# A change to a kernel

A Trainium2 kernel in raw Bass. Each change is traced through the code before it is run; then its result is given, and at the end why.

## The inputs

From the reference program:

~~~python
D_MODEL = 2048
BATCH = 1
SEQ = 256
DEPTH = 1
GRID_W = 64
CTX_LEN = 256
EPS = 1e-6
N_BRANCH = 3
N_MOD = 6
N_HEADS = 16
N_KV_HEADS = 4
HEAD_DIM = 128
GROUP = N_HEADS // N_KV_HEADS
ROPE_PAIRS = HEAD_DIM // 4
ROPE_THETA = 10000.0
Q_BLOCK = 128
Q_WIDTH = N_HEADS * HEAD_DIM
KV_WIDTH = N_KV_HEADS * HEAD_DIM
LRU_WIDTH = D_MODEL
LRU_BLOCKS = 16
LRU_BLOCK = LRU_WIDTH // LRU_BLOCKS
LRU_CONV = 4
LRU_C = 8.0
SC_WIDTH = D_MODEL
SC_CONV = 3
PEER_HEADS = 8
PEER_NKEYS = 128
PEER_EXPERTS = PEER_NKEYS * PEER_NKEYS
PEER_QDIM = 256
PEER_TOPK = 16
PEER_BLOCK = 64
IN_SPLITS = (Q_WIDTH, KV_WIDTH, KV_WIDTH, LRU_WIDTH, LRU_WIDTH, SC_WIDTH, SC_WIDTH, SC_WIDTH, N_BRANCH * D_MODEL)
IN_WIDTH = Q_WIDTH + 2 * KV_WIDTH + 2 * LRU_WIDTH + 3 * SC_WIDTH + N_BRANCH * D_MODEL
kernel_name = 'hybrid_dit_gqa_rglru_shortconv_peer'
~~~

The reference program's inputs, by name, type and shape:

~~~text
x: float32 [1, 256, 2048]
c: float32 [1, 2048]
ctx: float32 [1, 256, 2048]
c_ctx: float32 [2048]
w_mod: float32 [1, 2048, 12288]
b_mod: float32 [1, 12288]
norm_mix: float32 [1, 2048]
norm_ffn: float32 [1, 2048]
w_in: float32 [1, 2048, 19456]
q_norm: float32 [1, 128]
k_norm: float32 [1, 128]
lru_conv_w: float32 [1, 4, 2048]
lru_conv_b: float32 [1, 2048]
lru_wa: float32 [1, 2, 16, 128, 128]
lru_ba: float32 [1, 2, 2048]
lru_wx: float32 [1, 2, 16, 128, 128]
lru_bx: float32 [1, 2, 2048]
lru_lambda: float32 [1, 2, 2048]
sc_conv_w: float32 [1, 3, 2048]
sc_conv_b: float32 [1, 2048]
w_o_attn: float32 [1, 2048, 2048]
w_o_lru: float32 [1, 2048, 2048]
w_o_sc: float32 [1, 2048, 2048]
w_out: float32 [1, 2048, 2048]
peer_wq: float32 [1, 2048, 2048]
peer_k1: float32 [1, 8, 128, 128]
peer_k2: float32 [1, 8, 128, 128]
peer_u: float32 [1, 16384, 2048]
peer_v: float32 [1, 16384, 2048]
~~~

## The kernel

This version passes the check below. Parts that the changes do not touch are left out, as marked.

~~~python
import numpy as np
import concourse.bass as bass
from concourse import mybir
from contextlib import ExitStack
F32 = mybir.dt.float32
F32R = mybir.dt.float32r
U32 = mybir.dt.uint32
ALU = mybir.AluOpType
ACT = mybir.ActivationFunctionType
AX = mybir.AxisListType
P = 128
D = 2048
KT = D // P
T = 256
CW = 256
WIDE = 512
NW = D // WIDE
HK = KT // 2
NCH = D // CW
HEADS, KVH, HD = 16, 4, 128
GRID_W = 64
ROPE_PAIRS = HD // 4
EPS = 1e-6
LRU_TAPS, SC_TAPS = 4, 3
PH, NKEYS, TOPK = 8, 128, 16
EXPERTS = NKEYS * NKEYS
RING = 4
PIECE = HK // 2
SPLITS = 4
# ... lines 30 to 34 left out
MOD_H = 2 * 2 * NCH
LRU0 = MOD_H
# ... lines 37 to 55 left out
class Steps:
    def __init__(self, sem, names, primed=False):
        self.sem, self.names, self.ahead, self.next = sem, list(names), len(names) if primed else 0, 0
        assert len(set(self.names)) == len(self.names)
    def inc(self, name):
        assert self.names[self.next % len(self.names)] == name, (name, self.names[self.next % len(self.names)])
        self.next += 1
        return self.sem, 1
    def at(self, i, name):
        return self.sem, i * len(self.names) + (self.ahead + self.names.index(name) + 1)
ARENA = 212800
def build(nc, a_stream, a_params, a_consts, a_x, a_ctx, a_gates, a_crow, a_wmod, a_bmod, a_gffn, a_keys, a_u, a_v, out):
    ctx = ExitStack()
    with ctx:
# ... lines 70 to 72 left out
        def sem(name):
            return ctx.enter_context(nc.semaphore(name))
        OFF = -(-nc.sbuf_base // 32) * 32
        ctx.enter_context(nc.sbuf_tensor("arena", [P, ARENA // 4 + 8], F32))
        def sb(name, offset, shape, dt=F32):
            size = int(np.prod(shape[1:])) * 4
            assert offset % 32 == 0 and offset + size <= ARENA, (name, offset, size)
            return nc.alloc_sbuf_tensor_at(name, shape, dt, offset=OFF + offset)
        HB = HK * CW * 4
        W = [sb(f"w{s}", s * HB, [P, HK, CW]) for s in range(RING)]
        R_SPLIT = RING * HB
        PB = PIECE * CW * 4
        wh = [sb(f"wh{i}", R_SPLIT + i * PB, [P, PIECE, CW], F32R) for i in range(SPLITS)]
        wl = [sb(f"wl{i}", R_SPLIT + (SPLITS + i) * PB, [P, PIECE, CW], F32R) for i in range(SPLITS)]
# ... lines 87 to 90 left out
        hc, hx = [[both[:, w, i, :, :] for i in (0, 1)] for w in (0, 1)]
        R_BR = 131072
        br = pair("br", R_BR)
        R_Y = 163840
        y = sb("y", R_Y, [P, 2, D])
# ... lines 96 to 99 left out
        R_D = R_C + 1312 + CCW * 4
        ones = sb("ones", R_D, [P, P])
        sT = sb("sT", R_D + 512, [P, KT, 2])
        mcol = sb("mcol", R_D + 640, [P, 2 * KT, 2])
        cof = sb("cof", R_D + 896, [P, 2, 2 * KT])
        tiny = sb("tiny", R_D + 1152, [P, 2])
        def pc(name, i=0, n=1):
            return par[:, PCOLS[name][0] + i:PCOLS[name][0] + i + n]
        ident = con[:, 0:P]
        rotm = con[:, P:2 * P]
        cosT = con[:, 2 * P:2 * P + T]
        sinT = con[:, 2 * P + T:2 * P + 2 * T]
# ... lines 112 to 123 stand in the diff
        ub = sb("ub", o, [P, 2, 2 * T]); o += 4096
        tt_ = sb("tt", o, [P, 2, 2 * T]); o += 4096
        aa = sb("aa", o, [P, 2, 2 * T]); o += 4096
        sq = sb("sq", o, [P, 2, 2 * T]); o += 4096
        iu = sb("iu", o, [P, 2, 2 * T]); o += 4096
        hf = sb("hf", o, [P, 2 * T]); o += 2048
        hb = sb("hb", o, [P, 2 * T]); o += 2048
# ... lines 131 to 156 left out
        st = sb("st", R_D + 3264, [P, 8, 4])
# ... lines 158 to 167 left out
        NU, NV = 4, 8
        U = [sb(f"u{i}", R_HX + 16384 + 8192 * i, [P, D]) for i in range(NU)]
        V = [sb(f"v{i}", at, [P, D]) for i, at in enumerate(
# ... lines 171 to 204 left out
        ps = ctx.enter_context(nc.psum_tensor("ps", [P, 8, 2 * T], F32))
        arrived = [sem(f"arrived{s}") for s in range(RING)]
        piece_used = sem("piece_used")
        hi_done, lo_done = sem("hi_done"), sem("lo_done")
        apart_count = [sem("apart_dve"), sem("apart_pool")]
        par_in, xs_in = sem("par_in"), sem("xs_in")
        wg_in, x2_in, m_in = sem("wg_in"), sem("x2_in"), sem("m_in")
        mr_in = [sem(f"mr_in{i}") for i in range(NM)]
        products_done, m2_in = sem("products_done"), sem("m2_in")
        crow_in, brow_in, m_stored = sem("crow_in"), sem("brow_in"), sem("m_stored")
        rows_in = sem("rows_in")
# ... lines 216 to 232 stand in the diff
                   [f"{w}{b}" for w in ("r0_", "i0_", "r1_", "i1_", "t0_", "t1_", "e0_", "e1_", "sq")] + ([] if b else ["gs"])], primed=True)
        VT = Steps(sem("dve_taps"), [f"tap{b}{k}" for b in (0, 1) for k in range(4)], primed=True)
        VL = Steps(sem("dve_lru"), [w for b in (0, 1) for w in [f"{w}{b}" for w in ("iu", "rc", "n1", "n2")] + ([] if b else ["gp", "gx"])
                   + [f"{w}{b}" for w in ("a", "dq", "dr", "sf", "sc", "sx", "hs")] + ([] if b else ["gl"])
                   + [f"{w}{b}" for w in ("ly", "bh", "bl")]], primed=True)
        VZ = Steps(sem("dve_pad"), ["lru", "sc"])
        AO = [Steps(sem(f"act_out{b}"), ["sg"], primed=True) for b in range(3)]
        VO = [Steps(sem(f"dve_out{b}"), ["z"] + ["ya"] * (b > 0), primed=True) for b in range(3)]
# ... lines 241 to 243 left out
        AC = Steps(sem("act_silu"), ["sig"])
# ... lines 245 to 249 left out
        AK = Steps(sem("act_kv"), [f"{w}{h}" for h in range(KVH) for w in ("sq", "rt")])
        PK = Steps(sem("pe_kv"), [f"{w}{h}" for h in range(KVH) for w in ("ss", "rot")])
        SB = (4, 5, 2)
        units = [(c, hh, qt) for c in (0, 1) for hh in (0, 1) for qt in (0, 1)]
        def of_half(name, units_, c):
            return [f"{name}{c}{hh}{qt}" for hh, qt in (divmod(n, 2) for n in units_)]
        PN = Steps(sem("pe_qnorm"), ["ss", "rot"], primed=True)
        AN = Steps(sem("act_qnorm"), ["sq", "rt"], primed=True)
        VN = Steps(sem("dve_qnorm"), ["rc", "qn", "t1", "t2", "qr"], primed=True)
# ... lines 259 to 261 left out
        AQ = Steps(sem("act_q"), [w for c in (0, 1) for w in
                   of_half("ex", (0, 1, 2), c) + of_half("pt", (0,), c) + of_half("ex", (3,), c) + of_half("pt", (1, 2, 3), c)], primed=True)
        two_steps = lambda a, b, n, c: of_half(a, (n,), c) + of_half(b, (n,), c)
        VQ = Steps(sem("dve_q"), [w for c in (0, 1) for w in
                   two_steps("mx", "nm", 0, c) + two_steps("mx", "nm", 1, c) + two_steps("rs", "pn", 0, c)
                   + two_steps("mx", "nm", 2, c) + two_steps("rs", "pn", 1, c) + two_steps("mx", "nm", 3, c)
                   + two_steps("rs", "pn", 2, c) + [f"av{c}0", f"al{c}0"] + two_steps("rs", "pn", 3, c) + [f"av{c}1", f"al{c}1"]],
                   primed=True)
        staged = sem("staged")
        AS = Steps(sem("act_sc"), ["cg0", "cg1"], primed=True)
        VS = Steps(sem("dve_sc"), [w for i in (0, 1) for w in [f"cu{i}"] + [f"k{k}{b}_{i}" for k in range(SC_TAPS) for b in (0, 1)] + [f"{w}{i}" for w in ("bg", "bh", "bl")]], primed=True)
        VW = Steps(sem("dve_wout"), [f"{w}{c}{t}" for c in (0, 1) for t in (0, 1) for w in ("m", "a")], primed=True)
        VF = Steps(sem("dve_ffn"), ["g1", "rc0"] + [f"{w}{t}{half}" for half in (0, 1) for t in (0, 1) for w in ("hm", "ha")] + ["acc0"])
        AF = Steps(sem("act_ffn"), ["ss0", "ss1", "rt"] + [f"hT{k}" for k in range(KT)])
        PF = Steps(sem("pe_ffn"), [f"hT{k}" for k in range(KT)])
        PR = Steps(sem("pe_route"), ["s0", "s1"])
        AR = Steps(sem("act_queries"), ["q"])
        AX_ = Steps(sem("act_gates"), ["ex0", "ex1"])
        top = [f"{w}{s}" for s in (0, 1) for w in ("ma", "ia", "mr", "mb", "ib")]
        VR = Steps(sem("dve_route"), [w + f"_{t}" for t in (0, 1) for w in top + ["cand", "ma2", "ia2", "mr2", "mb2", "ib2",
                   "fi", "nm", "hi", "lo", "fp", "o1", "p1", "e1", "o2", "p2", "e2", "idx", "rg", "gt"]])
        AG = Steps(sem("act_gelu"), ["sg0", "sg1"])
        AE = Steps(sem("act_experts"), [f"dg{t}{k}" for t in (0, 1) for k in range(TOPK)], primed=True)
        VE = Steps(sem("dve_experts"), [w for t in (0, 1) for w in [f"d{t}{k}" for k in range(TOPK)]
                   + [f"{w}{t}" for w in ("g1", "g2", "g3", "g4", "w")]], primed=True)
# ... lines 287 to 293 stand in the diff
        def apart(engine):
            engine.sem_inc(apart_count[engine is nc.gpsimd], 1)
        @block.sync
        def _(sp):
            for s in range(RING):
                sp.dma_start(W[s][:, :, :], a_stream[s].rearrange("p (k n) -> p k n", n=CW)).then_inc(arrived[s], 16)
            def load(i, s):
                sp.dma_start(W[s][:, :, :], a_stream[bass.ds(i * RING + s, 1), :, :].rearrange("o p (k n) -> (o p) k n", n=CW))\
                    .then_inc(arrived[s], 16)
            def by_pe(i0, i1):
                with sp.Fori(i0, i1) as i:
# ... lines 305 to 311 stand in the diff
                    load(i, s)
            by_pe(WQ0 // RING + 1, HALVES // RING)
            for t in (0, 1):
                sp.wait_ge(*VX.at(0, f"o{t}"))
                sp.dma_start(out[t], acc[:, t, :]).then_inc(stored, 16)
            sp.wait_ge(stored, 32)
        @block.tensor
        def _(pe):
            for st_ in PRIMED_P:
                pe.sem_inc(st_.sem, st_.ahead)
            mm = nc.tensor.matmul
            def pieces(first, turn, per, p0, n):
                for p in range(p0, p0 + n):
                    pe.wait_ge(lo_done, turn * per + 2 * (first - LRU0) + p + 1)
                    yield (p - p0) * PIECE, wh[p % SPLITS], wl[p % SPLITS]
            def proj(first, turn, p0, outs, moving, per=8, part=range(4)):
                for p in part:
                    (k0, hi, lo), = pieces(first, turn, per, p0 + p, 1)
                    for kk in range(PIECE):
                        k = p * PIECE + kk
                        started = set()
                        for blk in (0, 1):
                            cols = slice(blk * P, (blk + 1) * P)
                            for w, parts in ((hi, (0, 1)), (lo, (0,))):
                                for i, src in enumerate(moving):
                                    bank, c0 = outs(blk, i)
                                    for part_ in parts:
                                        last = mm(ps[:, bank, c0:c0 + T], w[:, kk, cols], src[part_][:, k, :],
                                                  start=(k == 0 and bank not in started), stop=(k == KT - 1), skip_group_check=True)
                                        started.add(bank)
                    last.then_inc(piece_used, 1)
            def proj_both(first, turn, p0, banks, per=8, part=range(4)):
                for p in part:
                    (k0, hi, lo), = pieces(first, turn, per, p0 + p, 1)
                    for kk in range(PIECE):
                        k = p * PIECE + kk
                        for blk in (0, 1):
                            cols = slice(blk * P, (blk + 1) * P)
                            for n, (w, part_) in enumerate(((hi, 0), (hi, 1), (lo, 0))):
                                last = mm(ps[:, banks + blk, :].rearrange("p (s t) -> p s t", s=2), w[:, kk, cols], both[:, :, part_, k, :],
                                          start=(k == 0 and n == 0), stop=(k == KT - 1 and n == 2), skip_group_check=True)
                    last.then_inc(piece_used, 1)
            def tokens(first, turn, per, p0, outs, still):
                for p in range(4):
                    (k0, hi, lo), = pieces(first, turn, per, p0 + p, 1)
                    for kk in range(PIECE):
                        k = p * PIECE + kk
                        for t, (src, tile) in enumerate(still):
                            out_, first_in_bank = outs(t)
                            cols = slice(tile * P, (tile + 1) * P)
                            mm(out_, src[0][:, k, cols], hi[:, kk, :], start=(k == 0 and first_in_bank), stop=False, skip_group_check=True)
                            mm(out_, src[0][:, k, cols], lo[:, kk, :], start=False, stop=False, skip_group_check=True)
                            last = mm(out_, src[1][:, k, cols], hi[:, kk, :], start=False, stop=(k == KT - 1), skip_group_check=True)
                    last.then_inc(piece_used, 1)
            def wide(first, turn, per, p0, bank, src, part=range(8)):
                for p in part:
                    (k0, hi, lo), = pieces(first, turn, per, p0 + p, 1)
                    hi, lo = (x[:, :, :].rearrange("p (k a) n -> p k (a n)", a=2) for x in (hi, lo))
                    for kk in (0, 1):
                        k = 2 * p + kk
                        for t in (0, 1):
                            rows = slice(t * P, (t + 1) * P)
                            mm(ps[:, bank + t, :], src[0][:, k, rows], hi[:, kk, :], start=(k == 0), stop=False)
# ... lines 375 to 410 stand in the diff
                    pe.wait_ge(*(AL.at(j, "e1_0") if b else AL.at(j - 1, "e1_1")))
                    pe.wait_ge(*(VL.at(j, "iu0") if b else VL.at(j - 1, "iu1")))
                    for d in (0, 1):
                        for w in (0, 1):
                            mm(ps[:, 3 + 2 * w + d, :], wg[:, b, 2 * d + w, :], ub[:, b, :], start=True, stop=True)\
                                .then_inc(*PL.inc(f"g{b}{d}{'ri'[w]}"))
                pe.wait_ge(*VL.at(j - 1, "gl"))
                proj(LRU0, j, 4, lambda blk, i: (2, blk * T), (hx,))
                pe.wait_ge(wg_in, j * 16 + 16)
                gate_products(0)
                if more:
                    pe.wait_ge(*AD.at(j, "pad1"))
                    proj_both(LRU0, j, 8, 0)
                gate_products(1)
            with pe.Fori(0, NCH - 1) as j:
                lru_turn(j, True)
            lru_turn(NCH - 1, False)
            def out_turn(n, h0, j, between=None):
                pe.wait_ge(*AO[n].at(j - 1, "sg"))
                wide(h0, j, 16, 0, 0, hx)
                if between is not None:
                    between(j)
                if n == 0:
                    pe.wait_ge(*VL.at(NCH - 1, "bl1"))
                elif n == 1:
                    pe.wait_ge(*VQ.at(KVH - 1, "al11"))
                else:
                    pe.wait_ge(*VS.at(NCH // 2 - 1, "bl1"))
                pe.wait_ge(*VO[n].at(j - 1, "z"))
# ... lines 440 to 443 left out
            def turned_y(j):
                pe.wait_ge(*VO[2].at(j, "ya"))
                if j:
                    pe.wait_ge(*YL.at(j - 1, "l1"))
                for kk in range(4):
                    for t in (0, 1):
                        last = nc.tensor.transpose(ps[:, 4 + kk // 2, (kk % 2 * 2 + t) * P:(kk % 2 * 2 + t + 1) * P],
# ... lines 451 to 493 left out
            def attention_turn(g, more):
                for c in (0, 1):
# ... lines 496 to 503 left out
                    def turned(m):
# ... lines 505 to 508 left out
                        for kt in range(4):
                            last = nc.tensor.transpose(ps[:, 6, kt * P:(kt + 1) * P], pr[:, n % 3, kt * P:(kt + 1) * P], ident)
                        last.then_inc(*PQ.inc(f"t{c}{hh}{qt}"))
                    def weighted(hh):
# ... lines 513 to 515 left out
                        for kt in range(4):
                            last = mm(ps[:, 7, 0:T], vS[:, kt, :], pT[:, hh, kt, :], start=(kt == 0), stop=(kt == 3))
# ... lines 518 to 579 left out
            for k in range(KT):
# ... lines 581 to 584 left out
                for t in (0, 1):
                    last = nc.tensor.transpose(ps[:, 4 + k % 4, t * P:(t + 1) * P], hN[:, t, k * P:(k + 1) * P], ident)
                last.then_inc(*PF.inc(f"hT{k}"))
            pe.wait_ge(*AF.at(0, f"hT{KT - 1}"))
            def route(turn, slot0):
                for q in (0, 1):
                    s = slot0 + q
                    pe.wait_ge(arrived[s], turn * 16 + 16 * (WQ0 // RING + 1))
                    for kk in range(HK):
                        k = q * HK + kk
                        for blk in (0, 1):
                            last = mm(ps[:, 4, blk * T:(blk + 1) * T], W[s][:, kk, blk * P:(blk + 1) * P], hT[:, k, :],
                                      start=(k == 0 and blk == 0), stop=(k == KT - 1), skip_group_check=True)
                    last.then_inc(piece_used, 2)
            def scores(h, first=False):
# ... lines 600 to 603 left out
                for t in (0, 1):
                    for s in (0, 1):
                        last = mm(ps[:, 5 + t, s * NKEYS:(s + 1) * NKEYS], qT[:, s, t * P:(t + 1) * P], keys[:, s, :],
                                  start=(s == 0), stop=True, skip_group_check=True)
                    last.then_inc(*PR.inc(f"s{t}"))
            def experts(h, *tiles):
                for t in tiles:
                    for k in range(TOPK):
# ... lines 612 to 614 left out
                        if k == 0:
                            pe.wait_ge(*(VA.at(h, "ac0") if t else VA.at(h - 1, "ac1")))
                        for b in range(4):
                            last = mm(ps[:, b, :], dg[:, k % 4, :], V[n % NV][:, b * 512:(b + 1) * 512],
                                      start=(k == 0), stop=(k == TOPK - 1))
                        last.then_inc(*PE_.inc(f"v{t}{k}"))
# ... lines 621 to 624 left out
            with pe.Fori(0, PH // 2 - 1) as i:
# ... lines 626 to 633 left out
        def _(act):
            for st_ in PRIMED_A:
                act.sem_inc(st_.sem, st_.ahead)
            fn = nc.scalar.activation
            act.dma_start(par[:, :], a_params).then_inc(par_in, 16)
            act.dma_start(con[:, :], a_consts).then_inc(par_in, 16)
            act.dma_start(xs[:, 0:2, :], a_ctx.rearrange("(t p) d -> p t d", p=P)).then_inc(xs_in, 16)
# ... lines 641 to 667 stand in the diff
            split(LRU0, 0, 0, 5)
            split(LRU0, 0, 0, 6)
            def pads(j, used):
                act.wait_ge(piece_used, used)
                for b in (0, 1):
                    act.wait_ge(*VT.at(j - 1, f"tap{b}3"))
                    fn(pad[:, b, :, LRU_TAPS // 2:LRU_TAPS // 2 + T], ps[:, b, :].rearrange("p (s t) -> p s t", s=2), ACT.Copy)\
                        .then_inc(*AD.inc(f"pad{b}"))
            pads(0, 2 * LRU0 + 4)
            split(LRU0, 0, 0, 7)
            def lru_turn(j, more):
                def gate_work(b):
                    for d in (0, 1):
                        for w, name in enumerate(("ba", "bx")):
                            act.wait_ge(*PL.at(j, f"g{b}{d}{'ri'[w]}"))
                            fn(ps[:, 3 + 2 * w + d, :], ps[:, 3 + 2 * w + d, :], ACT.Sigmoid,
                               bias=par[:, bass.ds(j * 2 + (PCOLS[name][0] + d * KT + b), 1)]).then_inc(*AL.inc(f"{'ri'[w]}{d}_{b}"))
                    act.wait_ge(*(VL.at(j, "sx0") if b else VL.at(j - 1, "sx1")))
                    act.wait_ge(*AL.at(j, f"i1_{b}"))
                    for d in (0, 1):
                        fn(tt_[:, d, :], ps[:, 3 + d, :], ACT.Tanh, scale=cof[:, 0, bass.ds(j * 2 + (d * KT + b), 1)])\
# ... lines 689 to 693 left out
                    fn(sq[:, :, :], tt_[:, :, :], ACT.Sqrt, scale=4.0, bias=tiny[:, 0:1]).then_inc(*AL.inc(f"sq{b}"))
                for p in (8, 9, 10):
                    split(LRU0, j, 8, p)
                act.wait_ge(piece_used, j * 8 + (2 * LRU0 + 8))
                act.wait_ge(*VL.at(j - 1, "gl"))
                fn(gp[:, :], ps[:, 2, :], ACT.Square).then_inc(*AL.inc("gq"))
                split(LRU0, j, 8, 11)
                gate_work(0)
                act.wait_ge(*VL.at(j, "gx"))
                fn(gp[:, :], gp[:, :], ACT.Sigmoid, scale=GELU_S).then_inc(*AL.inc("gs"))
# ... lines 704 to 892 left out
            def gates(h, t):
                act.wait_ge(*VR.at(h, f"nm_{t}"))
                fn(gate[:, t, :], ts_[:, :], ACT.Exp, bias=tn[:, 0:1], accum_out=tn[:, 1:2]).then_inc(*AX_.inc(f"ex{t}"))
            def gelus(h, t):
                act.wait_ge(*VE.at(h, f"g3{t}"))
                fn(gw[:, :], gs[:, :], ACT.Sigmoid, scale=GELU_S).then_inc(*AG.inc(f"sg{t}"))
            def diagonals(h, t, routed=None):
                act.wait_ge(*VE.at(h, f"w{t}"))
                for k in range(TOPK):
                    n = t * TOPK + k
                    act.wait_ge(*(PE_.at(h, "v%d%d" % divmod(n - 4, TOPK)) if n >= 4 else PE_.at(h - 1, f"v1{TOPK - 4 + k}")))
                    fn(dg[:, k % 4, :], ident, ACT.Copy, scale=wt[:, t, k:k + 1]).then_inc(*AE.inc(f"dg{t}{k}"))
                    if k == 11 and routed is not None:
                        gates(routed, t)
            def turn(h, more=True, queries_too=True):
# ... lines 908 to 911 left out
                if not more:
                    act.wait_ge(*VE.at(h, "g31"))
# ... lines 914 to 923 left out
            with act.Fori(0, PH - 2) as h:
# ... lines 925 to 928 left out
        def _(dve):
            for st_ in PRIMED_V:
                dve.sem_inc(st_.sem, st_.ahead)
            tt, tsc, stt = nc.vector.tensor_tensor, nc.vector.tensor_scalar, nc.vector.scalar_tensor_tensor
            nc.vector.memset(ones[:, :], 1.0).then_inc(*V0_.inc("ones"))
            nc.vector.memset(tiny[:, 0:1], TINY).then_inc(*V0_.inc("tiny"))
# ... lines 935 to 951 stand in the diff
            tt(lm[1][:, :], lm[0][:, :], lam, ALU.max).then_inc(*V0_.inc("abs"))
            dve.wait_ge(*A0.at(0, "ez"))
            tsc(lm[3][:, :], lm[2][:, :], 2.0, None, ALU.add).then_inc(*V0_.inc("z2"))
            dve.wait_ge(*V0_.at(0, "z2"))
            nc.vector.reciprocal(lm[3][:, :], lm[3][:, :]).then_inc(*V0_.inc("rz"))
            dve.wait_ge(*V0_.at(0, "rz"))
            tt(lm[2][:, :], lm[2][:, :], lm[3][:, :], ALU.mult).then_inc(*V0_.inc("s"))
            dve.wait_ge(*V0_.at(0, "s"))
            tt(lm[3][:, :], lm[2][:, :], lm[2][:, :], ALU.mult).then_inc(*V0_.inc("s2"))
            dve.wait_ge(*V0_.at(0, "s2"))
            tsc(lm[4][:, :], lm[3][:, :], 1.0 / 17, None, ALU.mult).then_inc(*V0_.inc("q0"))
            for i in range(1, 8):
                dve.wait_ge(*V0_.at(0, f"q{i - 1}"))
                stt(lm[4][:, :], lm[4][:, :], 1.0 / (17 - 2 * i), lm[3][:, :], ALU.add, ALU.mult).then_inc(*V0_.inc(f"q{i}"))
            dve.wait_ge(*V0_.at(0, "q7"))
            stt(lm[4][:, :], lm[4][:, :], 1.0, lm[2][:, :], ALU.add, ALU.mult).then_inc(*V0_.inc("s1"))
            tsc(lm[5][:, :], lm[0][:, :], 0.0, None, ALU.max).then_inc(*V0_.inc("mx"))
            dve.wait_ge(*V0_.at(0, "mx"))
            stt(lm[5][:, :], lm[4][:, :], 2.0, lm[5][:, :], ALU.mult, ALU.add).then_inc(*V0_.inc("sp"))
# ... lines 971 to 1007 stand in the diff
                dve.wait_ge(*PL.at(j - 1, f"g{b}1i"))
                dve.wait_ge(*VL.at(j - 1, f"iu{b}"))
                uv = ub[:, b, :].rearrange("p (s t) -> p s t", s=2)
                for k in range(LRU_TAPS):
                    wk = par[:, bass.ds(j * 2 + (PCOLS["lru_w"][0] + k * KT + b), 1)]
                    if k == 0:
                        tsc(uv, pad[:, b, :, 0:T], wk, par[:, bass.ds(j * 2 + (PCOLS["lru_b"][0] + b), 1)],
                            ALU.mult, ALU.add).then_inc(*VT.inc(f"tap{b}0"))
                    else:
                        dve.wait_ge(*VT.at(j, f"tap{b}{k - 1}"))
                        stt(uv, pad[:, b, :, k:k + T], wk, uv, ALU.mult, ALU.add).then_inc(*VT.inc(f"tap{b}{k}"))
            def driven(j, b):
                dve.wait_ge(*AL.at(j, f"i1_{b}"))
                tt(iu[:, :, :], ps[:, 5:7, :], ub[:, b:b + 1, :].to_broadcast([P, 2, 2 * T]), ALU.mult).then_inc(*VL.inc(f"iu{b}"))
            def decays(j, b):
                dve.wait_ge(*AL.at(j, f"e1_{b}"))
                tsc(aa[:, :, :], aa[:, :, :], 1.0, 0.5, ALU.add, ALU.mult).then_inc(*VL.inc(f"rc{b}"))
                dve.wait_ge(*AL.at(j, f"sq{b}"))
                dve.wait_ge(*VL.at(j, f"rc{b}"))
                stt(tt_[:, :, :], tt_[:, :, :], 1.0, aa[:, :, :], ALU.add, ALU.mult).then_inc(*VL.inc(f"n1{b}"))
                dve.wait_ge(*VL.at(j, f"n1{b}"))
                stt(aa[:, :, :], tt_[:, :, :], 2.0, aa[:, :, :], ALU.subtract, ALU.mult).then_inc(*VL.inc(f"n2{b}"))
            def gelu_inner(j):
                dve.wait_ge(*AL.at(j, "gq"))
                tsc(gp[:, :], gp[:, :], GELU_A, 1.0, ALU.mult, ALU.add).then_inc(*VL.inc("gp"))
                dve.wait_ge(*VL.at(j, "gp"))
                tt(gp[:, :], gp[:, :], ps[:, 2, :], ALU.mult).then_inc(*VL.inc("gx"))
            def drives(j, b):
                dve.wait_ge(*VL.at(j, f"n2{b}"))
                tsc(tt_[:, :, :], aa[:, :, :], -2.0, -1.0, ALU.mult, ALU.add).then_inc(*VL.inc(f"a{b}"))
                tt(sq[:, :, :], sq[:, :, :], aa[:, :, :], ALU.mult).then_inc(*VL.inc(f"dq{b}"))
                dve.wait_ge(*VL.at(j, f"dq{b}"))
                tt(iu[:, :, :], iu[:, :, :], sq[:, :, :], ALU.mult).then_inc(*VL.inc(f"dr{b}"))
            def scans(j, b):
                scan = nc.vector.tensor_tensor_scan
                dve.wait_ge(*VL.at(j, f"dr{b}"))
                scan(hf[:, :], tt_[:, 0, :], iu[:, 0, :], 0.0, ALU.mult, ALU.add).then_inc(*VL.inc(f"sf{b}"))
                scan(hb[:, T - 1::-1], tt_[:, 1, T - 1::-1], iu[:, 1, T - 1::-1], 0.0, ALU.mult, ALU.add).then_inc(*VL.inc(f"sc{b}"))
                dve.wait_ge(*VL.at(j, f"sc{b}"))
                scan(hb[:, 2 * T - 1:T - 1:-1], tt_[:, 1, 2 * T - 1:T - 1:-1], iu[:, 1, 2 * T - 1:T - 1:-1], hb[:, 0:1],
                     ALU.mult, ALU.add).then_inc(*VL.inc(f"sx{b}"))
# ... lines 1049 to 1105 left out
            def y_low(j):
                for b in (0, 1):
                    dve.wait_ge(*AY.at(j, f"h{b}"))
                    rows = slice(4 * j + 2 * b, 4 * j + 2 * b + 2)
# ... lines 1110 to 1233 left out
            for i in range(NCH // 2):
                for w in (0, 1):
# ... lines 1236 to 1261 left out
                    rows = lambda x: x[:, bass.ds(i * 4 + 2 * w, 2), :].rearrange("p b t -> p (b t)")
# ... lines 1263 to 1310 left out
            def route(h, t, odd, used=True):
# ... lines 1312 to 1327 left out
                for s in (0, 1):
                    part = slice(s * NKEYS, (s + 1) * NKEYS)
# ... lines 1330 to 1392 left out
            def add(h, t):
# ... lines 1394 to 1420 left out
        def _(pool):
# ... lines 1422 to 1434 left out
            def rows_v(h, odd, t, k):
# ... lines 1436 to 1438 left out
                nc.gpsimd.indirect_dma_start(out=V[n % NV][:, :], out_offset=None, in_=a_v,
                                             in_offset=bass.IndirectOffsetOnAxis(ap=idx[:, odd, t, k:k + 1], axis=0)).then_inc(v_in[n % NV], 16)
# ... lines 1441 to 1457 left out
            with pool.Fori(0, PH // 2 - 1) as i:
# ... lines 1459 to 1461 left out
def kernel(**inputs):
# ... lines 1463 to 1465 left out
    def cols(v):
        v = v.reshape(-1, KT, P)
        return v.transpose(2, 0, 1).reshape(P, -1)
    def halves(w):
        n = w.shape[1] // CW
        return w.reshape(2, HK, P, n, CW).transpose(3, 0, 2, 1, 4).reshape(2 * n, P, HK * CW)
    def wides(w):
        n = w.shape[1] // WIDE
        return w.reshape(4, 4, P, n, WIDE).transpose(3, 0, 2, 1, 4).reshape(n, 4, P, HK * CW)
    w_mod, w_in = halves(a["w_mod"][0]), halves(a["w_in"][0])
    q, k, v, lx, lg, bg, cg, u, g0, g1, g2 = (int(x) // CW * 2 for x in np.cumsum(
        [0, D, KVH * HD, KVH * HD] + [D] * 7))
    take = lambda at, n=NCH: w_in[at:at + 2 * n].reshape(n, 2, P, HK * CW)
# ... lines 1479 to 1485 stand in the diff
    assert len(stream) == HALVES
    cc = np.stack([cols(a["c"])[:, :], cols(a["c_ctx"])], axis=2).reshape(P, 2 * KT)
    params = np.concatenate([
        cc, cols(a["b_mod"][0, :2 * D]), cols(a["norm_mix"]), a["q_norm"].reshape(P, 1), a["k_norm"].reshape(P, 1),
        cols(a["lru_conv_w"][0]), cols(a["lru_conv_b"]), cols(a["lru_ba"][0]), cols(a["lru_bx"][0]), cols(a["lru_lambda"][0]),
        cols(a["sc_conv_w"][0]), cols(a["sc_conv_b"])], axis=1)
    gates = np.stack([a["lru_wa"][0], a["lru_wx"][0]], axis=1)
    gates = gates.reshape(2, 2, NCH, 2, P, P).transpose(2, 4, 3, 0, 1, 5).reshape(NCH, P, -1)
    keys = np.stack([a["peer_k1"][0], a["peer_k2"][0]], axis=1).transpose(0, 3, 1, 2).reshape(PH, P, 2 * NKEYS)
    inv = (10000.0 ** (-np.arange(ROPE_PAIRS, dtype=np.float32) / ROPE_PAIRS)).astype(np.float32)
    pos = np.arange(T)
    row, col = (pos // GRID_W).astype(np.float32), (pos % GRID_W).astype(np.float32)
    angle = np.concatenate([row[:, None] * inv, row[:, None] * inv, col[:, None] * inv, col[:, None] * inv], axis=1).T
# ... lines 1499 to 1520 left out
~~~

## The check

Each version is built for the chip and then run in the instruction-level simulator with its race detector on. The run must end, and the outputs must be finite and agree with the reference within bounds. A version can fail by a data race, a semaphore race, a deadlock, NaN or inf, wrong values, a read of memory that it has not written, or a refusal by the build. The simulator fills memory that was never written with NaN and refuses most reads of bytes that still belong to an earlier tile.

## Change 1, to the kernel above

~~~diff
--- before.py
+++ after.py
@@ -112,12 +112,14 @@
         iota = con[:, 2 * P + 2 * T:CCW]
         xs = sb("xs", R_BR, [P, 4, D])
         xT = sb("xT", R_Y, [P, KT, 4 * P])
-        junk = sb("junk", R_SPLIT, [P, D])
-        ssq = sb("ssq", R_SPLIT + 8192, [P, 4])
-        rin0 = sb("rin0", R_SPLIT + 8224, [P, 4])
-        sig0 = sb("sig0", R_SPLIT + 8256, [P, 2 * KT])
-        mrow = sb("mrow", R_SPLIT + 16384, [P, 2 * D])
-        lm = [sb(f"lm{i}", R_SPLIT + 8448 + 128 * i, [P, 2 * KT]) for i in range(6)]
+        junk = sb("junk", R_Y, [P, D])
+        R_S = R_Y + KT * 4 * P * 4
+        ssq = sb("ssq", R_S, [P, 4])
+        rin0 = sb("rin0", R_S + 32, [P, 4])
+        sig0 = sb("sig0", R_S + 64, [P, 2 * KT])
+        sS = sb("sS", R_S + 192, [P, KT, 4], F32R)
+        lm = [sb(f"lm{i}", R_S + 448 + 128 * i, [P, 2 * KT]) for i in range(6)]
+        mrow = sb("mrow", R_S + 1216, [P, 2, 2 * CW])
         o = R_Y
         wg = sb("wg", o, [P, 2, 4, P]); o += 4096
         pad = sb("pad", o, [P, 2, 2, T + LRU_TAPS - 1]); o += 4160
@@ -216,17 +218,18 @@
         keys_in, x2_stored, last_in, stored = sem("keys_in"), sem("x2_stored"), sem("last_in"), sem("stored")
         u_in = [sem(f"u_in{i}") for i in range(NU)]
         v_in = [sem(f"v_in{i}") for i in range(NV)]
-        A0 = Steps(sem("act_start"), ["sig", "ez"] + [f"ss{i}" for i in range(4)] + ["rt"])
-        V0_ = Steps(sem("dve_start"), ["ones", "tiny", "eps", "st", "neg", "abs", "z2", "rz", "s", "s2", "q0"]
-                    + [f"q{i}" for i in range(1, 8)] + ["s1", "mx", "sp", "c4", "c8", "rin"] + [f"xn{i}" for i in range(4)]
-                    + [f"xT{k}" for k in range(KT)])
-        PM = Steps(sem("pe_mod"), ["rows"])
-        AH = Steps(sem("act_h"), [f"{w}{k}" for k in range(KT) for w in ("c", "x")])
+        A0 = Steps(sem("act_start"), ["sig", "ss0", "ez"] + [f"ss{i}" for i in range(1, 4)] + ["rt"])
+        V0_ = Steps(sem("dve_start"), ["ones", "tiny", "eps", "st", "sh", "sl", "neg", "abs", "z2", "rz", "s", "s2", "q0"]
+                    + [f"q{i}" for i in range(1, 8)] + ["s1", "mx", "sp", "c4", "c8", "rin"] + [f"xn{i}" for i in range(4)])
         P0 = Steps(sem("pe_start"), [f"xT{k}" for k in range(KT)])
-        VM = Steps(sem("dve_mod"), ["m0", "m1"], primed=True)
-        LAG = 2
-        VH = Steps(sem("dve_h"), ["col", "b", "sc"] + [w for k in range(KT + LAG) for w in
-                   [f"{w}{k}" for w in "cx" if k < KT] + [f"lo_{w}{k - LAG}" for w in "cx" if k >= LAG]])
+        MODS, MP = MOD_H // 4, 6
+        mod_hi, mod_lo = sem("mod_hi"), sem("mod_lo")
+        xt_copied = [sem("xt_dve"), sem("xt_act")]
+        rows_copied, rows_turned = sem("rows_copied"), sem("rows_turned")
+        VM = Steps(sem("dve_mod"), ["b0", "b1", "s0", "s1"])
+        AH = Steps(sem("act_h"), [f"{v}{w}" for w in "cx" for v in "hv"])
+        VH = Steps(sem("dve_h"), [f"lo_{w}" for w in "cx"])
+        SIDES = (("c", hc, 0, 1), ("x", hx, T, 0))
         PL = Steps(sem("pe_lru"), [f"g{b}{d}{w}" for b in (0, 1) for d in (0, 1) for w in "ri"], primed=True)
         AD = Steps(sem("act_pad"), ["pad0", "pad1"], primed=True)
         AL = Steps(sem("act_lru"), ["gq"] + [w for b in (0, 1) for w in
@@ -287,7 +290,7 @@
         VA = Steps(sem("dve_adds"), ["ac0", "ac1"], primed=True)
         PE_ = Steps(sem("pe_experts"), [f"v{t}{k}" for t in (0, 1) for k in range(TOPK)], primed=True)
         VX = Steps(sem("dve_last"), ["m0", "o0", "m1", "o1"])
-        PRIMED_V = [VM, VT, VL] + VO + [VN, VQ, VS, VW, VE, VA]
+        PRIMED_V = [VT, VL] + VO + [VN, VQ, VS, VW, VE, VA]
         PRIMED_A = [AD, AL] + AO + [AN, AQ, AS, AE]
         PRIMED_P = [PL, PN, PQ, PE_]
         block = ctx.enter_context(nc.Block())
@@ -305,7 +308,13 @@
                     for s in range(RING):
                         sp.wait_ge(piece_used, i * (2 * RING) + 2 * (s - RING + 1))
                         load(i, s)
-            by_pe(1, LRU0 // RING + 1)
+            for i in range(1, LRU0 // RING + 1):
+                for s in range(RING):
+                    if s < RING - 1:
+                        sp.wait_ge(mod_lo, MP * (i - 1) + 2 * (s + 1))
+                    else:
+                        sp.wait_ge(piece_used, 8 * i)
+                    sp.dma_start(W[s][:, :, :], a_stream[i * RING + s].rearrange("p (k n) -> p k n", n=CW)).then_inc(arrived[s], 16)
             with sp.Fori(LRU0 // RING + 1, WQ0 // RING + 1) as i:
                 for s in range(RING):
                     sp.wait_ge(lo_done, i * (2 * RING) + 2 * (s - RING + 1 - LRU0))
@@ -375,36 +384,55 @@
                             mm(ps[:, bank + t, :], src[0][:, k, rows], lo[:, kk, :], start=False, stop=False)
                             last = mm(ps[:, bank + t, :], src[1][:, k, rows], hi[:, kk, :], start=False, stop=(k == KT - 1))
                     last.then_inc(piece_used, 1)
-            def mod_turns(i0, i1):
-                with pe.Fori(i0, i1) as i:
-                    for c in (0, 1):
-                        pe.wait_ge(*VM.at(i - 1, f"m{c}"))
-                        for q in (0, 1):
-                            s = 2 * c + q
-                            pe.wait_ge(arrived[s], i * 16 + 16)
-                            for kk in range(HK):
-                                k = q * HK + kk
-                                last = mm(ps[0:2, c, 0:CW], sT[:, k, :], W[s][:, kk, :], start=(k == 0), stop=(k == KT - 1))
-                            last.then_inc(piece_used, 2)
-            pe.wait_ge(*V0_.at(0, "st"))
-            mod_turns(0, MOD_H // 8)
+            def mod_turn(c):
+                b = 2 * (c % 2)
+                if c >= 2:
+                    pe.wait_ge(rows_copied, 2 * (c - 1))
+                for p in range(MP):
+                    m = MP * c + p
+                    pe.wait_ge(mod_lo, m + 1)
+                    for kk in range(PIECE):
+                        k = p % 4 * PIECE + kk
+                        mm(ps[0:4, b + p // 4, 0:CW], sS[:, k, 0:4], wh[m % SPLITS][:, kk, :], start=(k == 0), stop=False, skip_group_check=True)
+                        last = mm(ps[0:2, b + p // 4, 0:CW], sS[:, k, 0:2], wl[m % SPLITS][:, kk, :], start=False,
+                                  stop=(k == KT - 1), skip_group_check=True)
+                    last.then_inc(piece_used, 1)
+                pe.wait_ge(arrived[RING - 1], 16 * (c + 1))
+                for kk in range(HK):
+                    last = mm(ps[0:2, b + 1, 0:CW], sT[:, HK + kk, :], W[RING - 1][:, kk, :], start=False, stop=(kk == HK - 1), skip_group_check=True)
+                last.then_inc(piece_used, 2)
+            def rows_turn(c):
+                pe.wait_ge(rows_copied, 2 * (c + 1))
+                if c:
+                    pe.wait_ge(*VM.at(c - 1, "s0"))
+                for i in range(4):
+                    last = nc.tensor.transpose(ps[:, 4, 4 * i:4 * i + 4], mrow[0:4, c % 2, i * P:(i + 1) * P], ident[0:4, 0:4])
+                last.then_inc(rows_turned, 1)
+            def first_piece(p):
+                pe.wait_ge(*VH.at((p + 1) * PIECE - 1, "lo_x"))
+                proj_both(LRU0, 0, 0, 0, part=(p,))
+            pe.wait_ge(*V0_.at(0, "sl"))
+            for c in range(3):
+                mod_turn(c)
             pe.wait_ge(par_in, 32)
             for k in range(KT):
                 if k == 0:
                     pe.wait_ge(*V0_.at(0, "xn3"))
                 if k >= 4:
-                    pe.wait_ge(*V0_.at(0, f"xT{k - 4}"))
+                    pe.wait_ge(xt_copied[k % 2], (k - 4) // 2 + 1)
                 for t in range(4):
                     last = nc.tensor.transpose(ps[:, 4 + k % 4, t * P:(t + 1) * P], xs[:, t, k * P:(k + 1) * P], ident)
                 last.then_inc(*P0.inc(f"xT{k}"))
-            mod_turns(MOD_H // 8, MOD_H // 4)
-            pe.wait_ge(*VM.at(MOD_H // 4 - 1, "m1"))
-            for i in range(2 * KT):
-                last = nc.tensor.transpose(ps[:, 2, 2 * i:2 * i + 2], mrow[0:2, i * P:(i + 1) * P], ident[0:2, 0:2])
-            last.then_inc(*PM.inc("rows"))
-            for p in range(4):
-                pe.wait_ge(*VH.at(0, f"lo_x{(p + 1) * PIECE - 1}"))
-                proj_both(LRU0, 0, 0, 0, part=(p,))
+            pe.wait_ge(xt_copied[0], KT // 2)
+            rows_turn(0)
+            rows_turn(1)
+            for c in range(3, MODS):
+                mod_turn(c)
+                rows_turn(c - 1)
+            first_piece(0)
+            rows_turn(MODS - 1)
+            for p in range(1, 4):
+                first_piece(p)
             def lru_turn(j, more):
                 def gate_products(b):
                     pe.wait_ge(*VT.at(j, f"tap{b}3"))
@@ -641,27 +669,58 @@
             act.dma_start(xs[:, 2:4, :], a_x.rearrange("(t p) d -> p t d", p=P)).then_inc(xs_in, 16)
             act.wait_ge(par_in, 32)
             fn(sig0[:, :], pc("c", 0, 2 * KT), ACT.Sigmoid).then_inc(*A0.inc("sig"))
-            act.wait_ge(*V0_.at(0, "abs"))
-            fn(lm[2][:, :], lm[1][:, :], ACT.Exp, scale=-1.0).then_inc(*A0.inc("ez"))
+            def mod_split(m):
+                c, p = divmod(m, MP)
+                act.wait_ge(arrived[p // 2], 16 * (c + 1))
+                if m >= SPLITS:
+                    act.wait_ge(piece_used, 8 * ((m - SPLITS) // MP) + (m - SPLITS) % MP + 1)
+                fn(wh[m % SPLITS][:, :, :], W[p // 2][:, p % 2 * PIECE:(p % 2 + 1) * PIECE, :], ACT.Copy).then_inc(mod_hi, 1)
+            def tiles(c):
+                act.wait_ge(*VM.at(c, "s1"))
+                for k in (2 * c, 2 * c + 1):
+                    for w, to, at, v in SIDES:
+                        x, scale, bias = xT[:, k, at:at + T], mcol[:, KT + k, v:v + 1], mcol[:, k, v:v + 1]
+                        fn(to[0][:, k, :], x, ACT.Identity, scale=scale, bias=bias).then_inc(*AH.inc("h" + w))
+                        act.wait_ge(*AH.at(k, "h" + w))
+                        fn(x, x, ACT.Identity, scale=scale, bias=bias).then_inc(*AH.inc("v" + w))
+            for m in range(4):
+                mod_split(m)
             act.wait_ge(xs_in, 32)
             for i in range(4):
                 if i:
                     act.wait_ge(*A0.at(0, f"ss{i - 1}"))
                 fn(junk[:, :], xs[:, i, :], ACT.Square, accum_out=ssq[:, i:i + 1]).then_inc(*A0.inc(f"ss{i}"))
+                mod_split(4 + 2 * i)
+                mod_split(5 + 2 * i)
+                if i == 0:
+                    act.wait_ge(*V0_.at(0, "abs"))
+                    fn(lm[2][:, :], lm[1][:, :], ACT.Exp, scale=-1.0).then_inc(*A0.inc("ez"))
             act.wait_ge(*A0.at(0, "ss3"))
             act.wait_ge(*V0_.at(0, "eps"))
             fn(rin0[:, :], ssq[:, :], ACT.Sqrt, scale=1.0 / D, bias=tiny[:, 1:2]).then_inc(*A0.inc("rt"))
+            for m in range(12, 3 * MP):
+                mod_split(m)
+            for k in range(1, KT, 2):
+                act.wait_ge(*P0.at(0, f"xT{k}"))
+                fn(xT[:, k, :], ps[:, 4 + k % 4, :], ACT.Copy).then_inc(xt_copied[1], 1)
             def split(first, turn, per, p, slots=None):
                 s, q = (p // 2) % RING, p % 2
                 act.wait_ge(arrived[s], turn * (per * 2) + 16 * ((first + p // 2) // RING + 1))
                 act.wait_ge(piece_used, turn * per + (2 * first + p - SPLITS + 1))
                 fn(wh[p % SPLITS][:, :, :], W[s][:, q * PIECE:(q + 1) * PIECE, :], ACT.Copy).then_inc(hi_done, 1)
-            for k in range(KT):
-                for w, to, at in (("c", hc, 0), ("x", hx, T)):
-                    act.wait_ge(*VH.at(0, f"{w}{k}"))
-                    if k % PIECE == 0 and w == "c":
-                        split(LRU0, 0, 0, k // PIECE)
-                    fn(to[0][:, k, :], xT[:, k, at:at + T], ACT.Copy).then_inc(*AH.inc(f"{w}{k}"))
+            for c in range(3, MODS):
+                for p in range(3):
+                    mod_split(MP * c + p)
+                for i in {3: (0,), 4: (1, 2)}.get(c, (c - 2,)):
+                    tiles(i)
+                for p in range(3, 6):
+                    mod_split(MP * c + p)
+            tiles(MODS - 2)
+            split(LRU0, 0, 0, 0)
+            split(LRU0, 0, 0, 1)
+            split(LRU0, 0, 0, 2)
+            tiles(MODS - 1)
+            split(LRU0, 0, 0, 3)
             act.wait_ge(*VZ.at(0, "lru"))
             act.dma_start(wg[:, :, :, :], a_gates[0].rearrange("p (b g n) -> p b g n", b=2, g=4)).then_inc(wg_in, 16)
             split(LRU0, 0, 0, AHEAD - 1)
@@ -935,17 +994,45 @@
             nc.vector.memset(tiny[:, 1:2], EPS).then_inc(*V0_.inc("eps"))
             dve.wait_ge(*A0.at(0, "sig"))
             tt(sT[:, :, :].rearrange("p k v -> p (k v)"), sig0[:, :], pc("c", 0, 2 * KT), ALU.mult).then_inc(*V0_.inc("st"))
+            dve.wait_ge(*V0_.at(0, "st"))
             def low(first, turn, per, p):
                 s, q = (p // 2) % RING, p % 2
                 dve.wait_ge(hi_done, turn * per + (2 * (first - LRU0) + p + 1))
                 tt(wl[p % SPLITS][:, :, :], W[s][:, q * PIECE:(q + 1) * PIECE, :], wh[p % SPLITS][:, :, :].bitcast(F32), ALU.subtract)\
                     .then_inc(lo_done, 1)
-            def mod_rows(i0, i1):
-                with dve.Fori(i0, i1) as i:
-                    for c in (0, 1):
-                        dve.wait_ge(piece_used, i * 8 + (4 * c + 4))
-                        nc.vector.tensor_copy(mrow[0:2, bass.ds(i * (2 * CW) + c * CW, CW)], ps[0:2, c, 0:CW]).then_inc(*VM.inc(f"m{c}"))
-            mod_rows(0, MOD_H // 8 - 1)
+            def mod_low(m):
+                c, p = divmod(m, MP)
+                dve.wait_ge(mod_hi, m + 1)
+                tt(wl[m % SPLITS][:, :, :], W[p // 2][:, p % 2 * PIECE:(p % 2 + 1) * PIECE, :], wh[m % SPLITS][:, :, :].bitcast(F32), ALU.subtract)\
+                    .then_inc(mod_lo, 1)
+            def mod_rows(c):
+                if c >= 2:
+                    dve.wait_ge(rows_turned, c - 1)
+                for b in (0, 1):
+                    dve.wait_ge(piece_used, 8 * c + (8 if b else 4))
+                    nc.vector.tensor_copy(mrow[0:4, c % 2, b * CW:(b + 1) * CW], ps[0:4, 2 * (c % 2) + b, 0:CW]).then_inc(rows_copied, 1)
+            def mod_cols(c):
+                dve.wait_ge(rows_turned, c + 1)
+                got = ps[:, 4, 0:16].rearrange("p (b v) -> p b v", v=4)
+                shift, scale = mcol[:, 2 * c:2 * c + 2, :], mcol[:, KT + 2 * c:KT + 2 * c + 2, :]
+                wide_ = lambda x: x.unsqueeze(2).to_broadcast([P, 2, 2])
+                tt(shift, got[:, 0:2, 0:2], wide_(pc("b_mod", 2 * c, 2)), ALU.add).then_inc(*VM.inc("b0"))
+                stt(scale, got[:, 2:4, 0:2], 1.0, wide_(pc("b_mod", KT + 2 * c, 2)), ALU.add, ALU.add).then_inc(*VM.inc("b1"))
+                dve.wait_ge(*VM.at(c, "b1"))
+                both_ = mcol.rearrange("p (h b) v -> p h b v", h=2)[:, :, 2 * c:2 * c + 2, :]
+                tt(both_, both_, ps[:, 4, 0:16].rearrange("p (h b v) -> p h b v", h=2, v=4)[:, :, :, 2:4], ALU.add).then_inc(*VM.inc("s0"))
+                dve.wait_ge(*VM.at(c, "s0"))
+                tt(scale, scale, wide_(pc("norm_mix", 2 * c, 2)), ALU.mult).then_inc(*VM.inc("s1"))
+            def tile_lows(c):
+                for k in (2 * c, 2 * c + 1):
+                    for w, to, at, v in SIDES:
+                        dve.wait_ge(*AH.at(k, "v" + w))
+                        tt(to[1][:, k, :], xT[:, k, at:at + T], to[0][:, k, :].bitcast(F32), ALU.subtract).then_inc(*VH.inc("lo_" + w))
+            nc.vector.tensor_copy(sS[:, :, 0:2], sT[:, :, :]).then_inc(*V0_.inc("sh"))
+            dve.wait_ge(*V0_.at(0, "sh"))
+            tt(sS[:, :, 2:4], sT[:, :, :], sS[:, :, 0:2].bitcast(F32), ALU.subtract).then_inc(*V0_.inc("sl"))
+            for m in range(MP):
+                mod_low(m)
             lam = pc("lam", 0, 2 * KT)
             tsc(lm[0][:, :], lam, -1.0, None, ALU.mult).then_inc(*V0_.inc("neg"))
             dve.wait_ge(*V0_.at(0, "neg"))
@@ -971,37 +1058,44 @@
             dve.wait_ge(*V0_.at(0, "sp"))
             tsc(cof[:, 0, :], lm[5][:, :], 4.0, None, ALU.mult).then_inc(*V0_.inc("c4"))
             tsc(cof[:, 1, :], lm[5][:, :], -8.0, None, ALU.mult).then_inc(*V0_.inc("c8"))
+            mod_rows(0)
+            for m in range(MP, 2 * MP):
+                mod_low(m)
             dve.wait_ge(*A0.at(0, "rt"))
             nc.vector.reciprocal(rin0[:, :], rin0[:, :]).then_inc(*V0_.inc("rin"))
             dve.wait_ge(*V0_.at(0, "rin"))
             for i in range(4):
                 tsc(xs[:, i, :], xs[:, i, :], rin0[:, i:i + 1], None, ALU.mult).then_inc(*V0_.inc(f"xn{i}"))
-            mod_rows(MOD_H // 8 - 1, MOD_H // 8)
-            for k in range(KT):
+                mod_low(2 * MP + i)
+            mod_rows(1)
+            for m in range(2 * MP + 4, 3 * MP):
+                mod_low(m)
+            for k in range(0, KT, 2):
                 dve.wait_ge(*P0.at(0, f"xT{k}"))
-                nc.vector.tensor_copy(xT[:, k, :], ps[:, 4 + k % 4, :]).then_inc(*V0_.inc(f"xT{k}"))
-            mod_rows(MOD_H // 8, MOD_H // 4)
-            dve.wait_ge(*PM.at(0, "rows"))
-            nc.vector.tensor_copy(mcol[:, :, :], ps[:, 2, 0:4 * KT].rearrange("p (b v) -> p b v", v=2)).then_inc(*VH.inc("col"))
-            dve.wait_ge(*VH.at(0, "col"))
-            tt(mcol[:, :, :], mcol[:, :, :], pc("b_mod", 0, 2 * KT).unsqueeze(2).to_broadcast([P, 2 * KT, 2]), ALU.add).then_inc(*VH.inc("b"))
-            dve.wait_ge(*VH.at(0, "b"))
-            stt(mcol[:, KT:2 * KT, :], mcol[:, KT:2 * KT, :], 1.0, pc("norm_mix", 0, KT).unsqueeze(2).to_broadcast([P, KT, 2]),
-                ALU.add, ALU.mult).then_inc(*VH.inc("sc"))
-            dve.wait_ge(*VH.at(0, "sc"))
-            for k in range(KT + LAG):
-                if k < KT:
-                    tsc(xT[:, k, 0:T], xT[:, k, 0:T], mcol[:, KT + k, 1:2], mcol[:, k, 1:2], ALU.mult, ALU.add).then_inc(*VH.inc(f"c{k}"))
-                    tsc(xT[:, k, T:2 * T], xT[:, k, T:2 * T], mcol[:, KT + k, 0:1], mcol[:, k, 0:1], ALU.mult, ALU.add)\
-                        .then_inc(*VH.inc(f"x{k}"))
-                if k >= LAG:
-                    i = k - LAG
-                    for w, to, at in (("c", hc, 0), ("x", hx, T)):
-                        dve.wait_ge(*AH.at(0, f"{w}{i}"))
-                        tt(to[1][:, i, :], xT[:, i, at:at + T], to[0][:, i, :].bitcast(F32), ALU.subtract).then_inc(*VH.inc(f"lo_{w}{i}"))
-                if k < KT and k % PIECE == PIECE - 1:
-                    low(LRU0, 0, 0, k // PIECE)
-            dve.wait_ge(*VH.at(0, f"lo_x{KT - 1}"))
+                nc.vector.tensor_copy(xT[:, k, :], ps[:, 4 + k % 4, :]).then_inc(xt_copied[0], 1)
+            mod_cols(0)
+            mod_cols(1)
+            mod_rows(2)
+            for c in range(3, MODS):
+                for p in range(3):
+                    mod_low(MP * c + p)
+                if c >= 3:
+                    mod_cols(c - 1) if c > 3 else None
+                for p in range(3, 6):
+                    mod_low(MP * c + p)
+                if c == 3:
+                    mod_cols(2)
+                for i in {3: (0,), 4: (1, 2)}.get(c, (c - 2,)):
+                    tile_lows(i)
+                mod_rows(c)
+            low(LRU0, 0, 0, 0)
+            tile_lows(MODS - 2)
+            mod_cols(MODS - 1)
+            low(LRU0, 0, 0, 1)
+            low(LRU0, 0, 0, 2)
+            tile_lows(MODS - 1)
+            low(LRU0, 0, 0, 3)
+            dve.wait_ge(*VH.at(KT - 1, "lo_x"))
             nc.vector.memset(pad[:, :, :, :], 0.0).then_inc(*VZ.inc("lru"))
             def taps(j, b):
                 dve.wait_ge(*AD.at(j, f"pad{b}"))
@@ -1479,7 +1573,7 @@
     out_of = lambda gate, w: np.concatenate([wides(a["w_in"][0][:, gate * CW // 2:gate * CW // 2 + D]), wides(w[0])], axis=1).reshape(-1, P, HK * CW)
     mix = lambda *parts: np.stack(parts, axis=1).reshape(-1, P, HK * CW)
     stream = np.concatenate([
-        w_mod[:MOD_H], mix(take(lx), take(lg)), out_of(g1, a["w_o_lru"]),
+        mix(w_mod[:MOD_H // 2].reshape(NCH, 2, P, HK * CW), w_mod[MOD_H // 2:MOD_H].reshape(NCH, 2, P, HK * CW)), mix(take(lx), take(lg)), out_of(g1, a["w_o_lru"]),
         w_in[k:k + 4], w_in[v:v + 4], w_in[q:q + 2 * NCH], out_of(g0, a["w_o_attn"]),
         mix(take(cg), take(u), take(bg)), out_of(g2, a["w_o_sc"]),
         wides(a["w_out"][0]).reshape(-1, P, HK * CW), halves(a["peer_wq"][0])])
~~~

### Trace

1. Hunks in order.
- Scratch: `junk` moves to R_Y; `ssq`, `rin0`, `sig0`, new `sS` (F32R), `lm`, `mrow` ([P,2,512]) move to R_S = R_Y + 32768.
- Counters: `A0` reordered; `V0_` gains `sh` and `sl` and loses its `xT` names; `PM` and `LAG` dropped; `mod_hi`, `mod_lo`, `xt_copied`, `rows_copied`, `rows_turned` added; the steps of `VM`, `AH`, `VH` renamed, `VM` no longer primed.
- `PRIMED_V` loses `VM`.
- SP: 8 unrolled loads per slot, gated on `mod_lo` (slots 0-2) and `piece_used` (slot 3).
- PE: `mod_turn` (banks 0-3), `rows_turn` (bank 4), `first_piece`.
- ACT: `mod_split`, `tiles`, odd `xT` copies.
- DVE: `mod_low`, `mod_rows`, `mod_cols`, `tile_lows` and their order, in two hunks.
- Host: `w_mod` shift and scale halves interleaved.

2. Scratch. `junk` covers `xT` for k = 0..3. Is it overwritten while in use? ACT waits `ss3` before `rt`; DVE waits `rt` before `xn`; PE waits `xn3` before `P0`; both `xT` copiers wait on `P0`. Ordered. `mrow` ends at 196608 + 1216 + 4096 = 201920; the line placing R_C is left out, so that neighbour cannot be checked.

3. `A0` and `V0_`. ACT issues sig, ss0, ez, ss1..ss3, rt; DVE issues ones, tiny, eps, st, sh, sl, neg, abs. Both agree with the name lists. The wait on `abs` comes after splits 4 and 5 on ACT. DVE needs `mod_hi` 6 before reaching `neg`, and that is given by split 5. No cycle there.

4. Sizes. MOD_H = 32, so MODS = 8, with MP = 6 pieces per turn. Each `mod_turn` adds 6 + 2 = 8 to `piece_used`, so eight turns give 64 = 2·LRU0, which is what `pads` and `split` assume. Split of LRU piece 0 waits for 61, and `wh[0]` was last used by m = 44, at count 59. It holds.

5. SP. For i = 8, slot 0 waits `mod_lo` 44: m = 42 and 43 of turn 7 are done. Slot 3 waits `piece_used` 64, the end of turn 7. Each reload follows its slot's last reader.

6. Host order. The mix gives slots 0,1 = shift K halves and 2,3 = scale K halves. `mod_turn` takes pieces 0-3 into bank b, pieces 4-5 into b+1, and slot 3 directly with `sT` for k = 8..15. Rows 0:2 hold the main products, rows 2:4 the low part of `s`; both are written before `mod_rows` reads `ps[0:4]`. The arithmetic in `mod_cols` adds rows 2:4 back in `s0`. The values agree.

7. Banks. `mod_turn(c)` for c ≥ 2 waits `rows_copied` 2(c−1), so the copy of turn c−2 is finished. `rows_turn` writes bank 4 after `xt_copied[0]` = 8, so DVE's last read of bank 4 (k = 12) is over. For c > 0 it also waits `s0` of turn c−1, the last PSUM read. The Trainium skill's PSUM page asks for guarding by bank and quadrant; these waits do that.

8. Odd `xT` copies. PE waits `xt_copied[1]` only up to 6, leaving k = 13 and 15. Can `tiles(6)` read k = 13 too early? Later ACT splits raise `mod_hi`, DVE waits on those, and ACT waits on `VM` from DVE. ACT is strict FIFO on the Trainium skill's TensorE page, so the chain covers the copies.

9. First three turns, checked for cycles. PE runs `mod_turn(0..2)`. DVE supplies `mod_low` 0-5, then `mod_rows(0)` (`piece_used` 4, 8), lows 6-11, `rt`, xn0 and low 12 up to xn3 and low 15, `mod_rows(1)` (12, 16), lows 16-17. ACT split 16 needs m = 12 used, count 17; PE turn 2 needs `rows_copied` 2 and `mod_lo` 13. All are available. PE then transposes, `rows_turn(0)` and `rows_turn(1)` follow, and `rows_turned` reaches 2 once DVE's `mod_cols(0)` gives `s0`. DVE passes `mod_cols(1)` and `mod_rows(2)`.

10. Turn c = 3. PE: `mod_turn(3)` needs `mod_lo` 19..24. DVE gives lows 18, 19, 20, skips the middle call (`if c > 3 else None`), then gives 21, 22, 23, so `mod_lo` = 24. Only then does `if c == 3: mod_cols(2)` wait for `rows_turned` 3. PE finishes `mod_turn(3)`, runs `rows_turn(2)` and raises it to 3. DVE goes on to `tile_lows(0)` and `mod_rows(3)`, so `rows_copied` = 8.

11. Turn c = 4. The PE loop is `mod_turn(c)` then `rows_turn(c - 1)`, so `rows_turn(3)` is queued after all of `mod_turn(4)`. That turn executes `pe.wait_ge(mod_lo, m + 1)` for m = 24..29, thus 25..30. DVE at c = 4 runs `mod_low` 24, 25, 26, making `mod_lo` 27. Then it runs `mod_cols(c - 1)` = `mod_cols(3)`, whose first line is `dve.wait_ge(rows_turned, c + 1)`, thus 4. Could `rows_turned` already be 4? Increments so far are `rows_turn(0)`, `(1)`, `(2)`: exactly 3, and `rows_turn` is the only printed incrementer.

12. Could PE get past piece 27 by another route? It waits for `mod_lo` 28. `mod_lo` is raised only in `mod_low`, on DVE, and `mod_low(27)` stands in `for p in range(3, 6)` after the blocked `mod_cols(3)`. PE waits for DVE at 28 while DVE waits for PE at 4. No other engine increments either semaphore.

13. The rest of the machine at that moment: ACT finishes `tiles(1)` and `tiles(2)` (`VM` s1 of turn 2 is done), splits 27 to 30, whose last needs m = 26 used, and then blocks at m = 31, which needs m = 27 consumed. SP blocks behind `mod_lo` in turn. Nothing breaks the cycle, and the timing of DMAs has no part in it.

14. Weighing. The accesses ahead of turn 4 are ordered by the printed waits, and no earlier fault showed. The cycle of step 12 follows from program order on PE and DVE and is met on every schedule, before any output is written. The forecast is a hang in the fifth modulation turn, with PE at `mod_lo` ≥ 28 and DVE at `rows_turned` ≥ 4.

Verdict before the run: it deadlocks (chance of passing: 3 in 100).

### Result

The version deadlocked.

~~~text
DeadlockException: Deadlock detected!
simulate(): machine quiescent with 53 timeline(s) still parked — deadlock:
  core 0 I-11993: parked on SemWait { wait: SyncWait { sync_type: semaphore, id: 178, ant_name: Some("dve_q"), wait_mode: sem_ge_imm, wait_value: Some(200), wait_reg: None }, receive_overhead_ns: 8 }
  core 0 I-216: parked on SemWait { wait: SyncWait { sync_type: semaphore, id: 143, ant_name: Some("mod_lo"), wait_mode: sem_ge_imm, wait_value: Some(28), wait_reg: None }, receive_overhead_ns: 0 }
  core 0 I-6681: parked on SemWait { wait: SyncWait { sync_type: semaphore, id: 104, ant_name: Some("piece_used"), wait_mode: sem_ge_imm, wait_value: Some(36), wait_reg: None }, receive_overhead_ns: 8 }
  core 0 I-732: parked on SemWait { wait: SyncWait { sync_type: semaphore, id: 143, ant_name: Some("mod_lo"), wait_mode: sem_ge_imm, wait_value: Some(28), wait_reg: None }, receive_overhead_ns: 29 }
[cut]
~~~

## Trying a fix

Steps 11 and 12 found it. The two `mod_lo` 28 lines fit PE at piece 27 and SP's slot 1 load for i = 5; `piece_used` 36 is ACT's split 31. DVE's `rows_turned` 4 is in the cut. All lows must precede `mod_cols(c - 1)`, as at c = 3.

~~~diff
--- before.py
+++ after.py
@@ -1080,10 +1080,7 @@
                 for p in range(3):
                     mod_low(MP * c + p)
-                if c >= 3:
-                    mod_cols(c - 1) if c > 3 else None
                 for p in range(3, 6):
                     mod_low(MP * c + p)
-                if c == 3:
-                    mod_cols(2)
+                mod_cols(c - 1)
                 for i in {3: (0,), 4: (1, 2)}.get(c, (c - 2,)):
                     tile_lows(i)
~~~

PE now gets all six lows of turn c before DVE waits for `rows_turn(c - 1)`, in turns 4 to 7 alike. ACT's `tiles(c - 2)` needs `mod_cols(c - 2)`, which DVE finished one turn earlier; `mod_rows(c)` still follows. `VM` keeps its order, and `s0` still guards bank 4. The tail passes on paper: `mod_cols(7)` needs only `first_piece(0)`. What remains is a fault the hang hid, in numerics or in a left-out address such as R_C. Chance of passing: 84 in 100.

The patched version passed the check.

The pass confirms that DVE's order was the fault. The patch cures it, though it was not run on a chip, and gives up DVE's `mod_cols(c - 1)` between its lows. "All lows must precede" holds only for the PE order as written: `rows_turn(c - 1)` after piece p == 2 would by count mend it too. "`mod_cols(7)` needs only `first_piece(0)`" is false: it waits for `rows_turn(7)`, hence also `rows_copied` 16 and `s0` of turn 6.

## Why change 1 failed

On two in-order queues, a wait must not stand before an instruction that the other queue needs in order to reach the increment waited for. Before the change PE turned the rows once, after all modulation turns, and DVE's `mod_rows` waited only for products already fed. The rule is the code's own program order. The Trainium skill's page on hangs names unsatisfiable semaphore waits as a cause of hangs, so a chip would hang too.

The trace in hindsight. The forecast of a hang in the fifth modulation turn was right. Steps 11 and 12 decided it, and step 13 placed ACT's block correctly. Step 2 rested on left-out lines for the neighbour after `mrow`; the deadlock did not settle that, nor steps 4 to 8 beyond the turn reached. The patched version keeps those places and passes the check.

To carry over. When a change hand-interleaves two engines' instruction streams, compare, in each trip whose branch or order differs from the others (here c = 3 and c = 4), how far each engine must get before the increment the other waits for.
